# A change to a kernel

A Trainium2 kernel in raw Bass. Each change is traced through the code before it is run; then its result is given, and at the end why.

## The inputs

From the reference program:

~~~python
D_MODEL = 1024
BATCH = 1
SEQ = 512
DEPTH = 2
CHUNK = 64
N_MIXERS = 2
N_A = (DEPTH + 1) // 2
N_B = DEPTH // 2
N_HEADS_A = 16
HEAD_DIM_A = D_MODEL // N_HEADS_A
Q_BLOCK = 128
D_RNN = D_MODEL
N_BLOCKS_B = 8
BLOCK_B = D_RNN // N_BLOCKS_B
CONV_B = 4
LRU_C = 8.0
D_FF = 2816
CONV_F = 3
D_PLE = 256
LN_EPS = 1e-5
ALPHA = (2.0 * DEPTH) ** 0.25
BETA = (8.0 * DEPTH) ** -0.25
kernel_name = "fox_rglru_deepnorm_convffn_hybrid"
~~~

The reference program's inputs, by name, type and shape:

~~~text
x: float32 [1, 512, 1024]
p: float32 [2, 1, 512, 256]
a_w_in: float32 [1, 1024, 3088]
a_b_f: float32 [1, 16]
a_w_out: float32 [1, 1024, 1024]
b_w_in: float32 [1, 1024, 2048]
b_conv_w: float32 [1, 4, 1024]
b_conv_b: float32 [1, 1024]
b_w_a: float32 [1, 8, 128, 128]
b_b_a: float32 [1, 8, 128]
b_w_i: float32 [1, 8, 128, 128]
b_b_i: float32 [1, 8, 128]
b_lam: float32 [1, 1024]
b_w_out: float32 [1, 1024, 1024]
f_w_up: float32 [2, 1024, 5632]
f_conv_w: float32 [2, 3, 5632]
f_conv_b: float32 [2, 5632]
f_w_down: float32 [2, 2816, 1024]
ln1_g: float32 [2, 1024]
ln1_b: float32 [2, 1024]
ln2_g: float32 [2, 1024]
ln2_b: float32 [2, 1024]
ple_w: float32 [2, 256, 1024]
ple_gate_w: float32 [2, 1024, 1024]
ple_gate_b: float32 [2, 1024]
~~~

## The kernel

This version passes the check below. Parts that the changes do not touch are left out, as marked.

~~~python
from contextlib import ExitStack
import concourse.bass as bass
from concourse import mybir
F32 = mybir.dt.float32
F32R = mybir.dt.float32r
BF16 = mybir.dt.bfloat16
ALU = mybir.AluOpType
ACT = mybir.ActivationFunctionType
AX_X = mybir.AxisListType.X
P = 128
SEQ = 512
D_MODEL = 1024
DEPTH = 2
HEADS = 16
HEAD_DIM = D_MODEL // HEADS
D_FF = 2816
D_PLE = 256
CONV_F = 3
CONV_B = 4
LN_EPS = 1e-5
ALPHA = (2.0 * DEPTH) ** 0.25
KT = D_MODEL // P
FT = D_FF // P
PAIRS = HEADS // 2
QT = SEQ // P
UNIT = KT * P
TOGETHER = 5
OUT_TOGETHER = (5, 7)
SHIFT_TILES = 3
SLOTS = 4
TURN_AT = 2
FIRST_AT = (1, 1, 4, 5, 6)
SECOND_AT = (0, 0, 2, 3, 4)
PARTS_AT = 4
PLE_AT = (1, 3)
EMB_READ = (0, 3, 5, 6, 7, 8, 8, 8, 8, 8)
MASKED = -3.0e38
LOG1P_TERMS = [1.0 / (2 * n + 1) for n in range(9)]
COLS = {}
def _columns():
    at = 0
    for layer in range(DEPTH):
        for name, n in (("ln1_g", KT), ("ln1_b", KT), ("ln2_g", KT), ("ln2_b", KT), ("gate_b", KT),
                        ("conv", 2 * FT * (CONV_F + 1))):
            COLS[name, layer] = at
            at += n
    for name, n in (("rg_conv", KT * (CONV_B + 1)), ("rg_ba", KT), ("rg_bi", KT), ("rg_lam", KT)):
        COLS[name] = at
        at += n
    return at
N_COLS = _columns()
class Phase:
    def __init__(self, slots, iters, widths, first, filled, lead):
        self.slots, self.iters, self.widths, self.first, self.filled, self.lead = (
            slots, iters, widths, first, filled, lead)
    def unit(self, i, r):
        return i * len(self.slots) + (self.first + r)
    def fills(self, i, r):
        s = self.slots[r]
        return i * self.slots.count(s) + (self.filled[s] + self.slots[:r + 1].count(s))
    def slot_free(self, i, r):
        return i * len(self.slots) + (self.first + r + 1 + SLOTS - self.lead[r])
    def done(self, i, r):
        return i * len(self.slots) + (self.first + r + 1 + SLOTS)
def plan():
    whole = [UNIT]
    down = [8 * P, 7 * P, 7 * P]
    want = [("qkv", [0, 1, 2], PAIRS, whole), ("out0", [0, 1, 2, 3], 2, whole),
            ("up0", [0, 1, 2, 3], 2 * FT // 4, whole), ("down0", [0, 1, 2] * 2, KT // 2, down),
            ("ple0", [0, 1], 1, whole), ("gate0", [2, 3, 0, 1], 2, whole),
            ("rg", [2, 3, 0, 1], 2 * KT // 4, whole), ("out1", [2, 3, 0, 1], 2, whole),
            ("up1", [2, 3, 0, 1], 2 * FT // 4, whole), ("down1", [2, 3, 0] * 2, KT // 2, down),
            ("ple1", [2, 3], 1, whole), ("gate1", [0, 1, 2, 3], 2, whole)]
    phases, first, last, filled = {}, 0, [-SLOTS] * SLOTS, [0] * SLOTS
    for name, slots, iters, widths in want:
        lead = [SLOTS] * len(slots)
        before, at = list(filled), first
        for _ in range(iters):
            for r, s in enumerate(slots):
                lead[r] = min(lead[r], at - last[s])
                last[s] = at
                filled[s] += 1
                at += 1
        phases[name] = Phase(slots, iters, (widths * len(slots))[:len(slots)], first, before, lead)
        first = at
    return phases
def hybrid_trunk_kernel(nc, xT, pT, w_square, w_down, w_forget, b_forget, w_lru, columns, outT):
    phases = plan()
    with ExitStack() as ctx:
        def sem(name):
            return ctx.enter_context(nc.semaphore(name))
        start = (nc.sbuf_base + 63) // 64 * 64
        size = 207 * 1024
        ctx.enter_context(nc.sbuf_tensor("arena", [P, size // 4], F32))
        at = [start]
        def place(name, shape, dt, where=None):
            n = 4 if dt != BF16 else 2
            for k in shape[1:]:
                n *= k
            n = (n + 63) // 64 * 64
            where = at if where is None else where
            t = nc.alloc_sbuf_tensor_at(name, shape, dt, offset=where[0])
            where[0] += n
            assert where[0] <= start + size, name
            return t
# ... lines 106 to 171 left out
        a = [next_at]
        next_hi = place("next_hi", [P, KT, SEQ], F32R, a)
        next_lo = place("next_lo", [P, KT, SEQ], F32R, a)
        banks = [ctx.enter_context(nc.psum_tensor(f"bank{n}", [P, SEQ], F32)) for n in range(8)]
        c_dram = nc.dram_tensor("forget_rows", (HEADS, SEQ), F32, kind="Internal").ap()
# ... lines 177 to 181 left out
        consts_set = sem("consts_set")
        x_hi_ready, x_lo_ready = sem("x_hi_ready"), sem("x_lo_ready")
        mix_hi_ready, mix_lo_ready = sem("mix_hi_ready"), sem("mix_lo_ready")
        fg_done, fg_chan, fg_turned, fg_abs, fg_exp, fg_steps, fg_summed, fg_rows = (
# ... lines 186 to 193 left out
        o_read = sem("o_read")
        tile_read = {n: sem(f"{n}_read") for n in phases if n not in ("qkv", "rg")}
        part_sum, shift_done, shift_ready, parts_ready, sum_ready, mean_done, var_done, var_ready = (
            sem(n) for n in ("part_sum", "shift_done", "shift_ready", "parts_ready", "sum_ready", "mean_done",
# ... lines 198 to 207 left out
        lam_exp, lam_abs = sem("lam_exp"), sem("lam_abs")
        rg_first, rg_conv, rg_gates, rg_sig, rg_sqrt, rg_gelu, rg_y = (
            sem(n) for n in ("rg_first", "rg_conv", "rg_gates", "rg_sig", "rg_sqrt", "rg_gelu", "rg_y"))
        rg_x_read, rg_g_read, emb_done = sem("rg_x_read"), sem("rg_g_read"), sem("emb_done")
        stored = sem("stored")
        block = ctx.enter_context(nc.Block())
        def tail(widths, r):
            return sum(widths[:r % 3])
        def one(t, m):
            return t[:, m, :] if isinstance(m, int) else t[:, bass.ds(m, 1), :].rearrange("p a n -> p (a n)")
        def next_tiles(r):
            return ((), (0,), (1,), (2, 3))[r]
        @block.sync
        def _(sp):
# ... lines 222 to 224 left out
            for name, ph in phases.items():
                base = square_first[0]
                n = len(ph.slots)
                with sp.Fori(0, ph.iters) as i:
                    for r, s in enumerate(ph.slots):
                        sp.wait_ge(unit_split, ph.slot_free(i, r))
                        w = ph.widths[r]
                        if name.startswith("down"):
                            c = tail(ph.widths, r)
                            src = w_down[bass.ds(i * (n // 3) + (int(name[-1]) * KT + r // 3), 1), :, c:c + w]
                        else:
                            src = w_square[bass.ds(i * n + (base + r), 1), :, :]
                        sp.dma_start(stage[:, s, 0:w],
                                     src.rearrange("a p n -> (a p) n")).then_inc(unit_loaded[s], 16)
                    if name == "rg":
                        for half in range(2):
                            sp.wait_ge(rg_gates, i * 2 + (half + 1))
# ... lines 242 to 285 left out
        def _(pe):
            pe.sem_inc(unit_used, SLOTS)
            def unit_ready(ph, i, r):
                pe.wait_ge(unit_split, ph.done(i, r))
            def three(out, s, c, m_hi, m_lo, first, last):
                pe.matmul(out, w_hi[:, s, c:c + P], m_hi, start=first, stop=False)
                pe.matmul(out, w_hi[:, s, c:c + P], m_lo, start=False, stop=False)
                return pe.matmul(out, w_lo[:, s, c:c + P], m_hi, start=False, stop=last)
            def whole_tile(ph, i, r, bank, hi, lo, beside={}):
                unit_ready(ph, i, r)
                for k in range(KT):
                    if k - 1 in beside:
                        beside[k - 1]()
                    mm = three(banks[bank][:], ph.slots[r], k * P, hi[:, k, :], lo[:, k, :], k == 0, k == KT - 1)
                mm.then_inc(unit_used, 1)
            def norm_shift(n):
                pe.wait_ge(part_sum, n + 1)
                pe.matmul(banks[6][:], shift_of[:], part_total[:], start=True, stop=True).then_inc(shift_done, 1)
            def token_sums(c, src, weights, start, stop):
                for t in range(QT):
                    mm = pe.matmul(banks[6][:, c + t:c + t + 1], src[:, t * P:(t + 1) * P], weights,
                                   start=start and t == 0, stop=stop, skip_group_check=True)
                return mm
            def norm_parts(n, step):
                if step == 0:
                    pe.wait_ge(parts_ready, n + 1)
                    pe.matmul(banks[7][:], mean_of[:], total[:], start=True, stop=False)
                    token_sums(0, shift, less_shift[:], True, False)
                if step == 1:
                    token_sums(0, total, mean_of[:, 0:1], False, False)
                if step == 2:
                    token_sums(QT, squares, mean_of[:, 0:1], False, False)
            def norm_sums(n):
                pe.wait_ge(sum_ready, n + 1)
                pe.matmul(banks[7][:], mean_of[:], x[:, KT - 1, :], start=False, stop=True).then_inc(mean_done, 1)
                token_sums(0, x[:, KT - 1, :], mean_of[:, 0:1], False, True)
                pe.wait_ge(square_done, (n + 1) * KT)
                token_sums(QT, dist[:, (KT - 1) % 2, :], mean_of[:, 0:1], False, True).then_inc(var_done, 1)
            def norm_spread(n):
                for t in range(QT):
                    pe.wait_ge(diag_ready, n * QT + t + 1)
                    mm = pe.matmul(banks[6][:, t * P:(t + 1) * P], mean_of[:], dist[:, 0, t * P:(t + 1) * P],
                                   start=True, stop=True, skip_group_check=True)
                mm.then_inc(spread_done, 1)
# ... lines 330 to 335 left out
            def turn_forget():
                pe.wait_ge(consts_set, 1)
                pe.wait_ge(fg_chan, 1)
                for t in range(QT):
                    mm = pe.transpose(banks[6][:, t * HEADS:(t + 1) * HEADS], z_chan[:, t * P:(t + 1) * P],
                                      ident[0:HEADS, 0:HEADS])
                mm.then_inc(fg_turned, 1)
            def sum_forget():
                pe.wait_ge(fg_steps, 1)
                for t in range(QT):
                    mm = pe.matmul(banks[7][0:HEADS, t * P:SEQ], fg[:, 5, t * HEADS:(t + 1) * HEADS],
                                   up_to[:, 0:SEQ - t * P], start=(t == 0), stop=(t == QT - 1),
                                   skip_group_check=True)
                mm.then_inc(fg_summed, 1)
            qkv = phases["qkv"]
            S_AT = [(3, 384), (4, 0), (3, 0), (2, 0)]
            def project(j, r, bank, beside={}):
                whole_tile(qkv, j, r, bank, x_hi, x_lo, beside)
            def scores(j, h):
                pe.wait_ge(exp_ready, j * 8 + (h * 4))
# ... lines 356 to 367 left out
            PT_AT = [(5, 0), (6, 0), (5, 0), (5, 256)]
            def turn_probs(j, h, step):
                if step == 0:
                    pe.wait_ge(probs_ready, j * 2 + (h + 1))
                pe.wait_ge(pt_read, j * 6 + (h * 3 + max(step, 1)))
                for kt in ((0,), (1,), (2, 3))[step]:
                    bank, c = PT_AT[kt]
                    for t in range(kt, QT):
                        a0 = (t * (t + 1) // 2 + kt) * P
                        mm = pe.transpose(banks[bank][:, c + (t - kt) * P:c + (t - kt + 1) * P],
                                          probs[:, h, a0:a0 + P], ident[:])
                mm.then_inc(pt_done, 1)
            def sum_values(j, h, tiles):
                if h == 0 and tiles[0] == 0:
                    pe.wait_ge(vt_read, j + 1)
                for kt in tiles:
                    w, c0 = (QT - kt) * P, sum(QT - t for t in range(kt)) * P
                    pe.wait_ge(pt_read, j * 6 + (h * 3 + min(kt, 2) + 2))
                    mm = pe.matmul(banks[7][h * HEAD_DIM:(h + 1) * HEAD_DIM, kt * P:SEQ],
                                   v_tok[:, kt, h * HEAD_DIM:(h + 1) * HEAD_DIM], probs_t[:, c0:c0 + w],
                                   start=(kt == 0), stop=(kt == QT - 1), skip_group_check=True)
                if tiles[-1] == QT - 1:
                    mm.then_inc(pv_done, 1)
            def turn_values(j):
                pe.wait_ge(kv_read, j * 2 + 2)
                pe.wait_ge(o_read, j + 1)
                for t in range(QT):
                    mm = pe.transpose(banks[7][:, t * P:(t + 1) * P], v_chan[:, t * P:(t + 1) * P], ident[:])
                mm.then_inc(vt_done, 1)
            def head(j, h, at):
                steps = (lambda: turn_probs(j, h, 0), lambda: turn_probs(j, h, 1),
                         lambda: turn_probs(j, h, 2), lambda: sum_values(j, h, (0, 1)),
                         lambda: sum_values(j, h, (2, 3)))
                beside = {}
                for k, step in zip(at, steps):
                    beside.setdefault(k, []).append(step)
                return {k: (lambda todo=todo: [step() for step in todo]) for k, todo in beside.items()}
            pe.wait_ge(x_lo_ready, KT)
            project(0, 0, 0, {1: turn_forget})
            project(0, 1, 1, {3: sum_forget})
            pe.wait_ge(q_read, 1)
            project(0, 2, 0)
            with pe.Fori(1, PAIRS) as j:
                scores(j - 1, 0)
                pe.wait_ge(kv_read, j * 2)
                project(j, 0, 0, {TURN_AT: lambda: turn_values(j - 1)})
                scores(j - 1, 1)
                project(j, 1, 1, head(j - 1, 0, FIRST_AT))
                pe.wait_ge(q_read, j + 1)
                project(j, 2, 0, head(j - 1, 1, SECOND_AT))
            EARLY_OUT = [(k, r) for r in range(3) for k in range(KT - 1)]
            def early_out(r, beside):
                unit_ready(phases["out0"], 0, r)
                for k, _ in EARLY_OUT[:KT - 1]:
                    if r == 0:
                        pe.wait_ge(mix_lo_ready, k + 1)
                    three(banks[r][:], phases["out0"].slots[r], k * P, mix_hi[:, k, :], mix_lo[:, k, :],
                          k == 0, False)
                    if k in beside:
                        beside[k]()
            scores(PAIRS - 1, 0)
            pe.wait_ge(kv_read, PAIRS * 2)
            early_out(0, {TURN_AT: lambda: turn_values(PAIRS - 1)})
            scores(PAIRS - 1, 1)
            early_out(1, head(PAIRS - 1, 0, FIRST_AT))
            pe.wait_ge(exp_ready, PAIRS * 8)
            early_out(2, head(PAIRS - 1, 1, SECOND_AT))
            def square_phase(name, hi, lo, ready, count, together, wide, between=None, bank_free=None, started=(),
# ... lines 436 to 456 left out
                with pe.Fori(1, ph.iters) as i:
                    for r in range(4):
                        pe.wait_ge(tile_read[name], i * 4 + (r + 1))
                        whole_tile(ph, i, r, r, hi, lo, beside_last if r == 3 else {})
            def down_tile(name, layer, i, half, beside={}):
                ph = phases[name]
                pe.wait_ge(tile_read[name], i * 2 + (half + 1))
                k = 0
                for part in range(3):
                    r = half * 3 + part
                    unit_ready(ph, i, r)
                    for c in range(ph.widths[r] // P):
                        if k >= FT - 4:
                            pe.wait_ge(h_lo_ready, layer * FT + 2 + k + 1)
                        if k - 1 in beside:
                            beside[k - 1]()
                        mm = three(banks[half][:], ph.slots[r], c * P, h_hi[:, k, :], h_lo[:, k, :],
                                   k == 0, k == FT - 1)
                        k += 1
                    mm.then_inc(unit_used, 1)
            def down_rounds(name, layer, a, b):
                with pe.Fori(a, b) as i:
                    for half in range(2):
                        down_tile(name, layer, i, half)
            def ple_tiles(name, layer, a, b):
                ph = phases[name]
                for m in range(a, b):
                    r, c = m // 4, m % 4
                    if c == 0:
                        unit_ready(ph, 0, r)
                    pe.wait_ge(p_lo_ready, (layer + 1) * 2)
                    if m >= 4:
                        pe.wait_ge(tile_read[name], m - 3)
                    for k in range(2):
                        mm = three(banks[2 + m % 4][:], ph.slots[r], (c * 2 + k) * P, p_hi[:, k, :], p_lo[:, k, :],
                                   k == 0, k == 1)
                    mm.then_inc(emb_done, 1)
                    if c == 3:
                        pe.wait_ge(emb_done, layer * KT + m + 1)
                        pe.sem_inc(unit_used, 1)
                if b == KT:
                    pe.wait_ge(tile_read[name], KT - 2)
            def rest_of_layer(layer):
                square_phase(f"out{layer}", mix_hi, mix_lo, mix_lo_ready, layer * KT,
                             OUT_TOGETHER[layer], 4, lambda: norm_shift(2 * layer), rg_bank_free if layer else None, () if layer else EARLY_OUT,
                             {PARTS_AT + step: (lambda step=step: norm_parts(2 * layer, step)) for step in range(3)})
                norm_sums(2 * layer)
                norm_spread(2 * layer)
                square_phase(f"up{layer}", x_hi, x_lo, x_lo_ready, (layer * 3 + 1) * KT, KT, 3)
                pe.wait_ge(tile_read[f"up{layer}"], 4 + 2 * FT - 2)
                down_rounds(f"down{layer}", layer, 0, KT // 4)
                norm_shift(2 * layer + 1)
                down_rounds(f"down{layer}", layer, KT // 4, KT // 2 - 1)
                down_tile(f"down{layer}", layer, KT // 2 - 1, 0)
                down_tile(f"down{layer}", layer, KT // 2 - 1, 1,
                          {2 * KT - 4 + 2 * step: (lambda step=step: norm_parts(2 * layer + 1, step)) for step in range(3)})
                ple_tiles(f"ple{layer}", layer, 0, PLE_AT[0])
                norm_sums(2 * layer + 1)
                ple_tiles(f"ple{layer}", layer, PLE_AT[0], PLE_AT[1])
                norm_spread(2 * layer + 1)
                ple_tiles(f"ple{layer}", layer, PLE_AT[1], KT)
                square_phase(f"gate{layer}", x_hi, x_lo, x_lo_ready, (layer * 3 + 2) * KT, KT, 3)
            def rg_bank_free(r):
                pe.wait_ge((rg_x_read, rg_g_read)[r // 2], KT + 1 + r % 2)
            rest_of_layer(0)
            rg = phases["rg"]
            pe.sem_inc(rg_gates, 2)
            def rg_gate_products(i, half):
                pe.wait_ge(rg_conv, i * 2 + (half + 1))
                pe.wait_ge(lru_w_loaded[half], (i + 1) * 16)
                pe.wait_ge(rg_sig, i * 2 + (half + 1))
                pe.matmul(banks[4 + half * 2][:], w_ai[:, half, 0:P], conv_x[:, half, :], start=True, stop=True)
                pe.matmul(banks[5 + half * 2][:], w_ai[:, half, P:2 * P], conv_x[:, half, :], start=True,
                          stop=True).then_inc(rg_gates, 1)
            def rg_round(i, first):
                for r in range(4):
                    if first:
                        pe.wait_ge(tile_read["gate0"], 4 + KT - 3 + r)
                    if r == 0 and first:
                        pe.wait_ge(x_lo_ready, 3 * KT + 1)
                    pe.wait_ge((rg_x_read, rg_g_read)[r // 2], i * 2 + (r % 2 + 1))
                    whole_tile(rg, i, r, r, next_hi, next_lo,
                               {k: (lambda k=k: pe.wait_ge(x_lo_ready, 3 * KT + k + 2)) for k in range(KT - 1)}
                               if first and r == 0 else {})
                    if r == 2:
                        rg_gate_products(i, 0)
                        rg_gate_products(i, 1)
            rg_round(0, True)
            with pe.Fori(1, rg.iters) as i:
                rg_round(i, False)
            rest_of_layer(1)
        @block.vector
        def _(dve):
            def log1p_twice(q, e, den, q2, acc):
                dve.tensor_scalar(den, e, 2.0, None, ALU.add)
                dve.drain()
                dve.reciprocal(q2, den)
                dve.drain()
                dve.tensor_tensor(q, e, q2, ALU.mult)
                dve.drain()
                dve.tensor_tensor(q2, q, q, ALU.mult)
                dve.drain()
                dve.tensor_scalar(acc, q2, LOG1P_TERMS[-1], None, ALU.mult)
                dve.drain()
                for c in LOG1P_TERMS[-2:0:-1]:
                    dve.scalar_tensor_tensor(acc, acc, c, q2, ALU.add, ALU.mult)
                    dve.drain()
                dve.scalar_tensor_tensor(acc, acc, LOG1P_TERMS[0], q, ALU.add, ALU.mult)
                dve.drain()
            def norm_tile(n, m):
                xm = x[:, m, :]
                dve.tensor_tensor(dist[:, m % 2, :], xm, shift[:], ALU.subtract).then_inc(dist_ready, 1)
            def layer_norm(n, layer, g):
                def center(m):
                    dve.tensor_tensor(x[:, m, :], x[:, m, :], banks[7][:], ALU.subtract)
                dve.wait_ge(mean_done, n + 1)
                center(0)
                center(1)
                dve.wait_ge(var_done, n + 1)
                dve.tensor_copy(norm_stat[:, 0:QT], banks[6][:, 0:QT])
                dve.drain()
                dve.tensor_tensor(norm_stat[:, 0:QT], banks[6][:, 0:QT], norm_stat[:, 0:QT], ALU.mult)
                dve.drain()
                dve.tensor_tensor(norm_stat[:, QT:2 * QT], banks[6][:, QT:2 * QT], norm_stat[:, 0:QT],
                                  ALU.subtract).then_inc(var_ready, 1)
                center(2)
                dve.wait_ge(dev_ready, n + 1)
                dve.reciprocal(norm_stat[:, 0:QT], norm_stat[:, QT:2 * QT])
                dve.drain()
                for t in range(QT):
                    dve.tensor_scalar(dist[:, 0, t * P:(t + 1) * P], ident[:], norm_stat[:, t:t + 1],
                                      float(D_MODEL), ALU.mult, ALU.mult).then_inc(diag_ready, 1)
                center(3)
                dve.drain()
                dve.wait_ge(spread_done, n + 1)
                for m in range(KT + 1):
                    if m < KT:
                        c = COLS[g, layer] + m
                        dve.scalar_tensor_tensor(x[:, m, :], x[:, m, :], cols[:, c:c + 1], banks[6][:],
                                                 ALU.mult, ALU.mult).then_inc(scaled, 1)
                    if m + 4 < KT:
                        center(m + 4)
                    if m > 0:
                        dve.wait_ge(x_hi_ready, (x_round[0] * KT) + m)
                        dve.tensor_tensor(x_lo[:, m - 1, :], x[:, m - 1, :], x_hi[:, m - 1, :].bitcast(F32),
                                          ALU.subtract).then_inc(x_lo_ready, 1)
                    dve.drain()
                x_round[0] += 1
            x_round = [0]
            def residual_phase(name, n, per_round, units):
                ph = phases[name]
                def residual(i, r, add_from, add_to):
                    dve.wait_ge(unit_used, ph.done(i, (r + 1) * units - 1))
                    xm = x[:, bass.ds(i * per_round + r, 1), :].rearrange("p a n -> p (a n)") \
                        if not isinstance(i, int) else x[:, i * per_round + r, :]
                    dve.scalar_tensor_tensor(xm, xm, ALPHA, banks[r][:], ALU.mult,
                                             ALU.add).then_inc(tile_read[name], 1)
                    dve.drain()
                    if add_from is not None:
                        dve.tensor_tensor(add_to, add_from, xm, ALU.add)
                def add_square(m, first):
                    dve.wait_ge(square_done, n * KT + m + 1)
                    if first:
                        dve.tensor_copy(squares[:], dist[:, 0, :])
                    else:
                        dve.tensor_tensor(squares[:], squares[:], dist[:, m % 2, :], ALU.add)
                    dve.drain()
# ... lines 624 to 642 left out
            for m in range(KT):
                dve.wait_ge(x_hi_ready, m + 1)
                dve.tensor_tensor(x_lo[:, m, :], x[:, m, :], x_hi[:, m, :].bitcast(F32),
                                  ALU.subtract).then_inc(x_lo_ready, 1)
            x_round[0] = 1
            dve.wait_ge(fg_done, 1)
# ... lines 649 to 665 left out
            def queries(j):
                dve.wait_ge(unit_used, phases["qkv"].done(j, 0))
                dve.wait_ge(s_done, j * 2)
                for h in range(2):
                    dve.tensor_scalar(q_ext[0:HEAD_DIM, h, :], banks[0][h * HEAD_DIM:(h + 1) * HEAD_DIM, :],
                                      HEAD_DIM ** -0.5, None, ALU.mult)
                dve.drain()
                dve.sem_inc(q_read, 1)
            def maxima(j, h):
                dve.wait_ge(s_done, j * 2 + (h + 1))
                for t, (bank, c) in ((3, (2, 0)), (2, (3, 0)), (0, (3, 384)), (1, (4, 0))):
                    mx = dve.tensor_reduce(stat[:, h, t:t + 1], banks[bank][:, c:c + (t + 1) * P], AX_X, ALU.max,
                                           negate=True)
                    mx.then_inc(max_ready, 1)
            def normalise(j, h):
                dve.wait_ge(exp_ready, j * 8 + (h * 4 + 4))
                dve.reciprocal(stat[:, h, 8:12], stat[:, h, 4:8])
                dve.drain()
                for t in range(QT):
                    a0, w = t * (t + 1) // 2 * P, (t + 1) * P
                    nm = dve.tensor_scalar(probs[:, h, a0:a0 + w], probs[:, h, a0:a0 + w],
                                           stat[:, h, 8 + t:9 + t], None, ALU.mult)
                dve.drain()
                dve.sem_inc(probs_ready, 1)
            def mixed(j):
                dve.wait_ge(mix_hi_ready, j + 1)
                lo = mix_lo[:, bass.ds(j, 1), :].rearrange("p a n -> p (a n)")
                hi = mix_hi[:, bass.ds(j, 1), :].rearrange("p a n -> p (a n)")
                dve.tensor_tensor(lo, banks[7][:], hi.bitcast(F32), ALU.subtract)
                dve.drain()
                dve.sem_inc(mix_lo_ready, 1)
                dve.sem_inc(o_read, 1)
# ... lines 698 to 720 left out
            normalise(PAIRS - 1, 0)
            maxima(PAIRS - 1, 1)
            normalise(PAIRS - 1, 1)
            mixed(PAIRS - 1)
            def conv_ffn(layer):
                name = f"up{layer}"
                base = COLS["conv", layer]
                with dve.Fori(0, FT // 2) as i:
                    for half in range(2):
                        for part in (1, 0):
                            r = half * 2 + part
                            c = (i * 4 + r) * (CONV_F + 1) + base
                            t = tmp[:, r, :]
                            dve.wait_ge(conv_first, layer * 2 * FT + i * 4 + (half * 2 + (2 - part)))
                            dve.scalar_tensor_tensor(t[:, 1:SEQ], banks[r][:, 0:SEQ - 1], cols[:, bass.ds(c + 1, 1)],
                                                     t[:, 1:SEQ], ALU.mult, ALU.add)
                            dve.drain()
                            dve.scalar_tensor_tensor(t[:, 2:SEQ], banks[r][:, 0:SEQ - 2], cols[:, bass.ds(c, 1)],
                                                     t[:, 2:SEQ], ALU.mult, ALU.add).then_inc(conv_done, 1)
                            dve.wait_ge(conv_done, layer * 2 * FT + i * 4 + (half * 2 + (2 - part)))
                        dve.sem_inc(tile_read[name], 2)
                        n = layer * FT + i * 2 + (half + 1)
                        dve.wait_ge(gelu_done, n)
                        dve.tensor_tensor(tmp[:, half * 2, :], tmp[:, half * 2, :], tmp[:, half * 2 + 1, :],
                                          ALU.mult).then_inc(h_ready, 1)
                        dve.wait_ge(h_hi_ready, n)
                        lo = h_lo[:, bass.ds(i * 2 + half, 1), :].rearrange("p a n -> p (a n)")
                        hi = h_hi[:, bass.ds(i * 2 + half, 1), :].rearrange("p a n -> p (a n)")
                        dve.tensor_tensor(lo, tmp[:, half * 2, :], hi.bitcast(F32), ALU.subtract)\
                            .then_inc(h_lo_ready, 1)
            def embed(layer):
                for k in range(2):
                    dve.wait_ge(p_hi_ready, layer * 2 + k + 1)
                    dve.tensor_tensor(p_lo[:, k, :], p_in[:, k, :], p_hi[:, k, :].bitcast(F32),
                                      ALU.subtract).then_inc(p_lo_ready, 1)
            def gate(layer):
                last = layer == DEPTH - 1
                with dve.Fori(0, 2) as i:
                    for r in range(4):
                        m = i * 4 + r
                        xm = x[:, bass.ds(m, 1), :].rearrange("p a n -> p (a n)")
                        dve.wait_ge(gated, i * 4 + (layer * KT + r + 1))
                        dve.tensor_tensor(tmp[:, r, :], tmp[:, r, :],
                                          emb[:, bass.ds(m, 1), :].rearrange("p a n -> p (a n)"), ALU.mult)
                        dve.drain()
                        dve.tensor_tensor(xm, xm, tmp[:, r, :], ALU.add).then_inc(emb_added, 1)
                        dve.drain()
                        if not last:
                            for m in next_tiles(r):
                                dve.wait_ge(x_hi_ready, i * 4 + (x_round[0] * KT + m + 1))
                                dve.tensor_tensor(one(next_lo, i * 4 + m), one(x, i * 4 + m),
                                                  one(next_hi, i * 4 + m).bitcast(F32),
                                                  ALU.subtract).then_inc(x_lo_ready, 1)
                x_round[0] += not last
            def rest_of_layer(layer):
                residual_phase(f"out{layer}", 2 * layer, 4, 1)
                dve.sem_inc(tile_read[f"up{layer}"], 4)
                layer_norm(2 * layer, layer, "ln1_g")
                dve.sem_inc(tile_read[f"down{layer}"], 2)
                conv_ffn(layer)
                embed(layer)
                residual_phase(f"down{layer}", 2 * layer + 1, 2, 3)
                layer_norm(2 * layer + 1, layer, "ln2_g")
                gate(layer)
            dve.sem_inc(h_lo_ready, 2)
            dve.sem_inc(emb_added, 4)
            for layer in range(DEPTH):
                dve.sem_inc(tile_read[f"out{layer}"], 4)
            rest_of_layer(0)
            dve.sem_inc(rg_x_read, 2)
            def rg_convolve(i, half):
                c = (i * 2 + half) * (CONV_B + 1) + COLS["rg_conv"]
                dve.wait_ge(rg_first, i * 2 + (half + 1))
                for lag in range(1, CONV_B):
                    dve.scalar_tensor_tensor(conv_x[:, half, lag:SEQ], banks[half][:, 0:SEQ - lag],
                                             cols[:, bass.ds(c + (CONV_B - 1 - lag), 1)],
                                             conv_x[:, half, lag:SEQ], ALU.mult, ALU.add)
                    dve.drain()
                dve.sem_inc(rg_x_read, 1)
                dve.sem_inc(rg_conv, 1)
            def rg_input(i, half):
                dve.wait_ge(rg_sig, i * 2 + (half + 3))
                dve.tensor_tensor(gate_i[:, half, :], gate_i[:, half, :], conv_x[:, half, :], ALU.mult)
            def rg_scan(i, half):
                dve.wait_ge(rg_sqrt, i * 2 + (half + 1))
                dve.scalar_tensor_tensor(drive[:], decay[:, half, :], 1.0, half_t[:, half, :], ALU.add, ALU.mult)
                dve.drain()
                dve.tensor_tensor(drive[:], drive[:], gate_i[:, half, :], ALU.mult)
                dve.drain()
                dve.tensor_tensor_scan(state[:, half, :], decay[:, half, :], drive[:], 0.0, ALU.mult, ALU.add)
                dve.drain()
            def rg_output(i, half):
                dve.wait_ge(rg_gelu, i * 2 + (half + 1))
                dve.tensor_tensor(state[:, half, :], state[:, half, :], gelu_g[:, half, :],
                                  ALU.mult).then_inc(rg_y, 1)
            def rg_low(i, half):
                dve.wait_ge(mix_hi_ready, i * 2 + (half + 1 + KT))
                m = i * 2 + half
                dve.tensor_tensor(one(mix_lo, m), state[:, half, :], one(mix_hi, m).bitcast(F32),
                                  ALU.subtract).then_inc(mix_lo_ready, 1)
            with dve.Fori(0, KT // 2) as i:
                for step in (rg_convolve, rg_input, rg_scan, rg_output, rg_low):
                    for half in range(2):
                        step(i, half)
            rest_of_layer(1)
        @block.scalar
        def _(act):
            x_round = [0]
            def norm_squares(n):
                act.wait_ge(shift_done, n + 1)
                act.copy(shift[:], banks[6][:]).then_inc(shift_ready, 1)
                for m in range(KT):
                    act.wait_ge(dist_ready, n * KT + m + 1)
                    act.activation(dist[:, m % 2, :], dist[:, m % 2, :], ACT.Square).then_inc(square_done, 1)
            def layer_norm(n, layer, b, beside=None):
                act.wait_ge(var_ready, n + 1)
                act.activation(norm_stat[:, QT:2 * QT], norm_stat[:, QT:2 * QT], ACT.Sqrt,
                               bias=LN_EPS).then_inc(dev_ready, 1)
                if beside is not None:
                    beside(-1)
                for m in range(KT):
                    c = COLS[b, layer] + m
                    act.wait_ge(scaled, n * KT + m + 1)
                    act.activation(x_hi[:, m, :], x[:, m, :], ACT.Identity, bias=cols[:, c:c + 1])
                    act.activation(x[:, m, :], x[:, m, :], ACT.Identity,
                                   bias=cols[:, c:c + 1]).then_inc(x_hi_ready, 1)
                    if beside is not None:
                        beside(m)
            act.dma_start(wf[:], w_forget).then_inc(fg_w_loaded, 16)
            act.dma_start(bf[:], b_forget).then_inc(fg_w_loaded, 16)
            for n in range(KT // 4, KT // 2):
                act.dma_start(x[:, 2 * n:2 * n + 2, :], xT[:, 2 * n:2 * n + 2, :]).then_inc(x_loaded[n], 16)
            act.dma_start(cols[:], columns).then_inc(cols_loaded, 16)
            for m in range(KT):
                if m % 2 == 0:
# ... lines 856 to 867 left out
            def keys(j, scored):
                act.wait_ge(unit_used, phases["qkv"].done(j, 1))
                if scored:
                    act.wait_ge(s_done, j * 2)
                act.dma_start(k_ext[HEAD_DIM:HEAD_DIM + 1, :, :],
                              c_dram.rearrange("(j h) n -> j h n", h=2)[bass.ds(j, 1), :, :]).then_inc(row_loaded, 16)
                for h in range(2):
                    act.copy(k_ext[0:HEAD_DIM, h, :], banks[1][h * HEAD_DIM:(h + 1) * HEAD_DIM, :])
                act.drain()
                act.sem_inc(kv_read, 1)
            def values(j, turned):
                act.wait_ge(unit_used, phases["qkv"].done(j, 2))
                if turned:
                    act.wait_ge(vt_done, j)
                act.copy(v_chan[:], banks[0][:]).then_inc(kv_read, 1)
            def token_values(j):
                act.wait_ge(vt_done, j + 1)
                act.copy(v_tok[:].rearrange("p t c -> p (t c)"), banks[7][:]).then_inc(vt_read, 1)
            def exponentials(j, h, weighed):
                if weighed:
                    act.wait_ge(pt_done, j * 6 - (3 - h * 3))
                for n, (t, (bank, c)) in enumerate(((3, (2, 0)), (2, (3, 0)), (0, (3, 384)), (1, (4, 0)))):
                    act.wait_ge(max_ready, j * 8 + (h * 4 + max(n + 1, 3 if n in (1, 2) else 0)))
                    a0, w = t * (t + 1) // 2 * P, (t + 1) * P
                    act.activation(probs[:, h, a0:a0 + w], banks[bank][:, c:c + w], ACT.Exp,
                                   bias=stat[:, h, t:t + 1], accum_out=stat[:, h, 4 + t:5 + t])
                    act.drain()
                    act.sem_inc(exp_ready, 1)
            def turned_probs(j, h, weighed):
                for step, (bank, a0, w) in enumerate(((5, 0, 512), (6, 512, 384), (5, 896, 384))):
                    act.wait_ge(pt_done, j * 6 + (h * 3 + step + 1))
                    if step == 0 and weighed:
                        act.wait_ge(pv_done, j * 2 + h)
                    act.copy(probs_t[:, a0:a0 + w], banks[bank][:, 0:w]).then_inc(pt_read, 1)
            def outputs(j):
                act.wait_ge(pv_done, j * 2 + 2)
                act.copy(mix_hi[:, bass.ds(j, 1), :].rearrange("p a n -> p (a n)"), banks[7][:])\
                    .then_inc(mix_hi_ready, 1)
            def attend(j, j_next, project_it, first):
                exponentials(j, 0, not first)
                token_values(j)
                exponentials(j, 1, not first)
                turned_probs(j, 0, not first)
                if project_it:
                    keys(j_next, True)
                turned_probs(j, 1, True)
                outputs(j)
                if project_it:
                    values(j_next, True)
            act.sem_inc(pt_read, 1)
            keys(0, False)
            values(0, False)
            attend(0, 1, True, True)
            with act.Fori(2, PAIRS) as j:
                attend(j - 1, j, True, False)
            attend(PAIRS - 1, None, False, False)
            def conv_ffn(layer):
                name = f"up{layer}"
                base = COLS["conv", layer]
                with act.Fori(0, FT // 2) as i:
                    for half in range(2):
                        act.wait_ge(unit_used, phases[name].done(i, half * 2 + 1))
                        act.wait_ge(h_lo_ready, i * 2 + (layer * FT + half + 1))
                        for part in (1, 0):
                            r = half * 2 + part
                            c = (i * 4 + r) * (CONV_F + 1) + base
                            act.activation(tmp[:, r, :], banks[r][:], ACT.Identity, bias=cols[:, bass.ds(c + 3, 1)],
                                           scale=cols[:, bass.ds(c + 2, 1)]).then_inc(conv_first, 1)
                        act.wait_ge(conv_done, i * 4 + (layer * 2 * FT + half * 2 + 1))
                        act.activation(tmp[:, half * 2 + 1, :], tmp[:, half * 2 + 1, :],
                                       ACT.Gelu_apprx_tanh).then_inc(gelu_done, 1)
                        act.wait_ge(h_ready, i * 2 + (layer * FT + half + 1))
                        act.copy(h_hi[:, bass.ds(i * 2 + half, 1), :].rearrange("p a n -> p (a n)"),
                                 tmp[:, half * 2, :]).then_inc(h_hi_ready, 1)
            def embedding_input(layer):
                act.wait_ge(unit_used, phases[f"up{layer}"].done(2 * FT // 4 - 1, 3))
                act.wait_ge(h_lo_ready, layer * FT + 2 + FT)
                act.dma_start(p_in[:], pT[layer]).then_inc(p_loaded, 16)
                act.wait_ge(p_loaded, 16 * (layer + 1))
                for k in range(2):
                    act.copy(p_hi[:, k, :], p_in[:, k, :]).then_inc(p_hi_ready, 1)
            def embedding(layer, a, b):
                for m in range(a, b):
                    act.wait_ge(emb_done, layer * KT + m + 1)
                    act.copy(emb[:, m, :], banks[2 + m % 4][:]).then_inc(tile_read[f"ple{layer}"], 1)
            def gate(layer):
                name = f"gate{layer}"
                with act.Fori(0, 2) as i:
                    for r in range(4):
                        act.wait_ge(unit_used, phases[name].done(i, r))
                        act.wait_ge(emb_added, i * 4 + (layer * KT + r + 1))
                        act.activation(tmp[:, r, :], banks[r][:], ACT.Sigmoid,
                                       bias=cols[:, bass.ds(i * 4 + (COLS["gate_b", layer] + r), 1)])\
                            .then_inc(gated, 1)
                        act.drain()
                        act.sem_inc(tile_read[name], 1)
                        if layer < DEPTH - 1:
                            for m in next_tiles(r):
                                act.wait_ge(emb_added, i * 4 + (4 + layer * KT + m + 1))
                                act.copy(one(next_hi, i * 4 + m), one(x, i * 4 + m)).then_inc(x_hi_ready, 1)
            def rest_of_layer(layer):
                norm_squares(2 * layer)
                layer_norm(2 * layer, layer, "ln1_b")
                conv_ffn(layer)
                embedding_input(layer)
                norm_squares(2 * layer + 1)
                act.sem_inc(tile_read[f"gate{layer}"], 4)
                layer_norm(2 * layer + 1, layer, "ln2_b",
                           lambda m: embedding(layer, EMB_READ[m + 1], EMB_READ[m + 2]))
                gate(layer)
            rest_of_layer(0)
            act.wait_ge(lam_abs, 2)
            act.sem_inc(rg_sig, 2)
            act.sem_inc(rg_g_read, 2)
            rg = phases["rg"]
            def col(c):
                return cols[:, c:c + 1] if isinstance(c, int) else cols[:, bass.ds(c, 1)]
            def rg_blocks(i, reused):
                if reused:
                    act.wait_ge(rg_y, i * 2)
                for half in range(2):
                    c = (i * 2 + half) * (CONV_B + 1) + COLS["rg_conv"]
                    act.wait_ge(unit_used, rg.done(i, half))
                    act.activation(conv_x[:, half, :], banks[half][:], ACT.Identity, bias=col(c + CONV_B),
                                   scale=col(c + (CONV_B - 1))).then_inc(rg_first, 1)
                for half in range(2):
                    m = i * 2 + half
                    act.wait_ge(rg_gates, m + 3)
                    act.activation(gate_r[:, half, :], banks[4 + half * 2][:], ACT.Sigmoid,
                                   bias=col(m + COLS["rg_ba"]))
                    act.activation(gate_i[:, half, :], banks[5 + half * 2][:], ACT.Sigmoid,
                                   bias=col(m + COLS["rg_bi"]))
                    act.drain()
                    act.sem_inc(rg_sig, 1)
                for half in range(2):
                    at = bass.ds(i * 2 + half, 1) if not isinstance(i, int) else slice(half, half + 1)
                    act.activation(decay[:, half, :], gate_r[:, half, :], ACT.Exp, scale=lam4[:, 0, at])
                    act.activation(half_t[:, half, :], gate_r[:, half, :], ACT.Tanh, scale=lam4[:, 5, at])
                act.drain()
                for half in range(2):
                    act.activation(half_t[:, half, :], half_t[:, half, :], ACT.Sqrt).then_inc(rg_sqrt, 1)
                for half in range(2):
                    act.wait_ge(unit_used, rg.done(i, 2 + half))
                    act.activation(gelu_g[:, half, :], banks[2 + half][:], ACT.Gelu_apprx_tanh).then_inc(rg_gelu, 1)
                    act.drain()
                    act.sem_inc(rg_g_read, 1)
                for half in range(2):
                    act.wait_ge(rg_y, i * 2 + (half + 1))
                    act.copy(one(mix_hi, i * 2 + half), state[:, half, :]).then_inc(mix_hi_ready, 1)
            rg_blocks(0, False)
            with act.Fori(1, rg.iters) as i:
                rg_blocks(i, True)
            rest_of_layer(1)
def _tiles(w):
    k, n = w.shape[0] // P, w.shape[1] // P
    return w.reshape(k, P, n, P).transpose(2, 1, 0, 3).reshape(n, P, k * P)
def _per_channel(v):
    return v.reshape(-1, P).T
def kernel(**inputs):
    import numpy as np
    import concourse.bacc as bacc
    from concourse.bass_utils import run_bass_kernel_spmd
    g = {k: np.asarray(v) for k, v in inputs.items()}
    w_in = g["a_w_in"][0]
    q, k, v = (_tiles(w_in[:, n * D_MODEL:(n + 1) * D_MODEL]) for n in range(3))
    square = [t for j in range(PAIRS) for t in (q[j], k[j], v[j])] + list(_tiles(g["a_w_out"][0]))
    def rest(layer):
        up = _tiles(g["f_w_up"][layer])
        out = [up[half * FT + j] for j in range(FT) for half in range(2)]
        ple = _tiles(g["ple_w"][layer])
        out += [np.concatenate([ple[4 * n + c] for c in range(4)], axis=1) for n in range(2)]
        return out + list(_tiles(g["ple_gate_w"][layer]))
    square += rest(0)
    rg = _tiles(g["b_w_in"][0])
    square += [rg[part * KT + 2 * i + half] for i in range(KT // 2) for part in range(2) for half in range(2)]
    square += list(_tiles(g["b_w_out"][0])) + rest(1)
    columns = []
    for layer in range(DEPTH):
        for name in ("ln1_g", "ln1_b", "ln2_g", "ln2_b", "ple_gate_b"):
# ... lines 1047 to 1066 left out
    ins = [nc.dram_tensor(n, a.shape, F32, kind="ExternalInput").ap() for n, a in arrays.items()]
    out = nc.dram_tensor("outT", (KT, P, SEQ), F32, kind="ExternalOutput").ap()
# ... lines 1069 to 1072 left out
~~~

## The check

Each version is built for the chip and then run in the instruction-level simulator with its race detector on. The run must end, and the outputs must be finite and agree with the reference within bounds. A version can fail by a data race, a semaphore race, a deadlock, NaN or inf, wrong values, a read of memory that it has not written, or a refusal by the build. The simulator fills memory that was never written with NaN and refuses most reads of bytes that still belong to an earlier tile.

## Change 1, to the kernel above

~~~diff
--- before.py
+++ after.py
@@ -32,6 +32,7 @@
 FIRST_AT = (1, 1, 4, 5, 6)
 SECOND_AT = (0, 0, 2, 3, 4)
 PARTS_AT = 4
+GATES_AT = (2, 7)
 PLE_AT = (1, 3)
 EMB_READ = (0, 3, 5, 6, 7, 8, 8, 8, 8, 8)
 MASKED = -3.0e38
@@ -535,12 +536,12 @@
                     if r == 0 and first:
                         pe.wait_ge(x_lo_ready, 3 * KT + 1)
                     pe.wait_ge((rg_x_read, rg_g_read)[r // 2], i * 2 + (r % 2 + 1))
-                    whole_tile(rg, i, r, r, next_hi, next_lo,
-                               {k: (lambda k=k: pe.wait_ge(x_lo_ready, 3 * KT + k + 2)) for k in range(KT - 1)}
-                               if first and r == 0 else {})
+                    beside = {}
+                    if first and r == 0:
+                        beside = {k: (lambda k=k: pe.wait_ge(x_lo_ready, 3 * KT + k + 2)) for k in range(KT - 1)}
                     if r == 2:
-                        rg_gate_products(i, 0)
-                        rg_gate_products(i, 1)
+                        beside = {GATES_AT[half]: (lambda half=half: rg_gate_products(i, half)) for half in range(2)}
+                    whole_tile(rg, i, r, r, next_hi, next_lo, beside)
             rg_round(0, True)
             with pe.Fori(1, rg.iters) as i:
                 rg_round(i, False)
@@ -783,11 +784,11 @@
                 layer_norm(2 * layer + 1, layer, "ln2_g")
                 gate(layer)
             dve.sem_inc(h_lo_ready, 2)
+            dve.sem_inc(rg_x_read, 2)
             dve.sem_inc(emb_added, 4)
             for layer in range(DEPTH):
                 dve.sem_inc(tile_read[f"out{layer}"], 4)
             rest_of_layer(0)
-            dve.sem_inc(rg_x_read, 2)
             def rg_convolve(i, half):
                 c = (i * 2 + half) * (CONV_B + 1) + COLS["rg_conv"]
                 dve.wait_ge(rg_first, i * 2 + (half + 1))
@@ -975,10 +976,10 @@
                 layer_norm(2 * layer + 1, layer, "ln2_b",
                            lambda m: embedding(layer, EMB_READ[m + 1], EMB_READ[m + 2]))
                 gate(layer)
+            act.sem_inc(rg_sig, 2)
+            act.sem_inc(rg_g_read, 2)
             rest_of_layer(0)
             act.wait_ge(lam_abs, 2)
-            act.sem_inc(rg_sig, 2)
-            act.sem_inc(rg_g_read, 2)
             rg = phases["rg"]
             def col(c):
                 return cols[:, c:c + 1] if isinstance(c, int) else cols[:, bass.ds(c, 1)]
~~~

### Trace

1. Hunks in diff order.
 - Constants: adds `GATES_AT = (2, 7)`.
 - PE `rg_round`: the two `rg_gate_products` calls leave their place after the r == 2 tile and become entries of a `beside` dict passed to `whole_tile`. Touches banks 2 and 4 to 7, `w_ai`, `conv_x`, `rg_conv`, `lru_w_loaded`, `rg_sig`, `rg_gates`.
 - DVE: `dve.sem_inc(rg_x_read, 2)` moves ahead of `rest_of_layer(0)`.
 - ACT: `act.sem_inc(rg_sig, 2)` and `act.sem_inc(rg_g_read, 2)` move ahead of `rest_of_layer(0)` and of the `lam_abs` wait.

2. `GATES_AT` is indexed by half, so at r == 2 the dict is {2: product(i, 0), 7: product(i, 1)}. The lambda binds `half=half`, so each key keeps its own half; `i` and `rg_gate_products` are in scope.

3. When does `whole_tile` call these? Its lines are `for k in range(KT):` and `if k - 1 in beside: beside[k - 1]()`. With KT = 8, k runs 0 to 7 and k - 1 runs -1 to 6.
 - k = 0: key -1, absent.
 - k = 3: key 2, product(i, 0) is issued.
 - k = 7: key 6, absent.
 - Key 7 would need k = 8, which does not occur. After the loop comes only `mm.then_inc(unit_used, 1)`; nothing flushes the remaining keys.
 The other dict, `for k in range(KT - 1)`, has keys 0 to 6 and is called in full. So product(i, 1) is never issued in any round.

4. Who waits for product(i, 1)? It carries a `.then_inc(rg_gates, 1)`, and `pe.sem_inc(rg_gates, 2)` starts the count at 2. Round 0 therefore ends at 3 instead of 4. On ACT, `rg_blocks(0, False)` has `act.wait_ge(rg_gates, m + 3)`: half 0 needs 3 and is met; half 1 has m = 1 and needs 4.

5. Can a later round supply the fourth increment? product(1, 0) waits `rg_conv` for 1*2 + 1 = 3. `rg_convolve(0, 0)` and (0, 1) bring it to 2; the third needs `rg_first` >= 3, an ACT increment in `rg_blocks(1, True)`, behind the stuck wait. Before that, PE at i = 1, r = 2 waits `rg_g_read` for 3, and ACT's count is still the initial 2, since its next `act.sem_inc(rg_g_read, 1)` is also behind the stuck wait. PE does reach round 1: at i = 0, r = 3 it needs `rg_g_read` 2, met; at i = 1, r = 0 and 1 it needs `rg_x_read` 3 and 4, met by the two convolutions. It stops at r = 2. DVE stops in `rg_input(0, 1)`, which waits `rg_sig` for 4 and sees 3. SP's printed wait at i = 1, half 1 asks `rg_gates` for 4 as well. Every engine on this path is closed off, on every schedule.

6. Does product(0, 0) itself get through inside tile 2? It needs `rg_conv` 1, from DVE after `rg_first` 1, from ACT after `unit_used` reaches `rg.done(0, 0)`, which tile 0 gives. `lru_w_loaded[0]` needs 16; SP's printed waits at i = 0 ask `rg_gates` for 1 and 2, met by the initial 2. The load lines themselves are left out. `rg_sig` needs 1, met. Its outputs are banks 4 and 5 while bank 2's group is open; `first_mm` clears only its own bank's bits by the Trainium skill's PSUM page, so tile 2's partial sum survives.

7. Does the earlier `rg_x_read` prime free banks 0 and 1 too soon? The first round also waits `tile_read["gate0"]` for 4 + 8 - 3 + r = 9 + r. ACT raises it after a drain following each sigmoid read, so 9 means gate tile i = 1, r = 0 has left bank 0; 10, 11, 12 cover banks 1, 2, 3. That ordering does not use the moved increment. No earlier printed wait on `rg_x_read` exists; `rg_bank_free` is used for layer 1, asking for 9 or 10.

8. Does the earlier `rg_sig` prime let a product overwrite banks 4 to 7 while layer 0 still reads them? The product waits `rg_conv`, raised by DVE after draining and after `rg_first`, which ACT increments after its layer-0 embedding reads and gate. DVE's own reads of banks 6 and 7 precede `rg_convolve` with drains. The chain holds without the old placement.

9. Does `rg_g_read` early matter? Banks 2 and 3 in round 0 are held by the `gate0` counts 11 and 12. The `lam_abs` wait still stands before `rg_blocks` reads `lam4`. The moved increments stay on their own engines, before those engines' later increments, so no wait gains a second ambiguous source.

10. Ranking: the certain fault is key 7 of `GATES_AT`, outside the reachable range -1 to 6. It leaves `rg_gates` at 3 while ACT needs 4 in the first recurrent round, before banks 6 and 7 are read there. The moved primes show no fault in the printed lines. Bank 6 is never read stale, because the wait blocks first. The forecast is a hang with ACT, DVE, PE and SP all waiting in the rg phase.

Verdict before the run: it deadlocks (chance of passing: 2 in 100).

### Result

The version deadlocked.

~~~text
DeadlockException: Deadlock detected!
simulate(): machine quiescent with 9 timeline(s) still parked — deadlock:
  Core 0: ACT waits for PE, PE waits for ACT.
  The program has branches, so an instruction said to be still to come may never run.
  Core 0: ACT is stuck at I-6431 (Activation, kernel.py:997): rg_gates (Sem181) is 3 and must be >= 4. PE I-3194 (Matmult, kernel.py:530) would add 1, but comes 13 instructions after I-3175, where PE is stuck.
  Core 0: PE is stuck at I-3175 (RegisterAlu, just before kernel.py:292): rg_g_read (Sem187) is 2 and must be >= 3. ACT I-6444 (Drain, just before kernel.py:1012) would add 1, but comes 14 instructions after I-6431, where ACT is stuck; 3 more instructions would add to it.
  Core 0: DVE is stuck at I-5306 (TensorTensor, kernel.py:804): rg_sig (Sem182) is 3 and must be >= 4. ACT I-6433 (Drain, just before kernel.py:1005) would add 1, but comes 2 instructions after I-6431, where ACT is stuck; 2 more instructions would add to it.
  Core 0: SP is stuck at I-6943 (FusedRegOps, just before kernel.py:243): rg_gates (Sem181) is 3 and must be >= 4. PE I-3194 (Matmult, kernel.py:530) would add 1, but comes 13 instructions after I-3175, where PE is stuck.
  Core 0: PL is stuck at I-6982 (FusedRegOps, just before kernel.py:280): unit_loaded2 (Sem102) i
~~~

## Trying a fix

Steps 3 to 5 already found it: ACT at rg_gates 3 of 4 lacks product(0, 1). PE at rg_g_read 2 of 3, DVE at rg_sig 3 of 4 and SP follow; the PL line is cut. The second key must be at most 6, keeping both products inside the tile.

~~~diff
--- before.py
+++ after.py
@@ -33,5 +33,5 @@
 SECOND_AT = (0, 0, 2, 3, 4)
 PARTS_AT = 4
-GATES_AT = (2, 7)
+GATES_AT = (2, 6)
 PLE_AT = (1, 3)
 EMB_READ = (0, 3, 5, 6, 7, 8, 8, 8, 8, 8)
~~~

Key 6 is called at k = 7, so each round adds two to rg_gates and ACT gets its 4. The waits now inside tile 2 need only tiles 0 and 1, the previous round and the lru load, so no cycle shows. Banks 4 to 7 lie apart from bank 2. The remaining risk is a race that the early increments or the left-out lines bring and the hang hid; rg_conv and gate0 appear to order those reuses. Chance of passing: 90 in 100.

The patched version passed the check.

The run confirms that key 6 is called, that both products are issued in every round, and that the moved increments pass the race detector; the patched version was not run on a chip. The patch cures the fault. It keeps every part of the change and gives up only the position after the tile's last product, which key 7 named. Another place to mend is `whole_tile`, with a call of the leftover key after its loop.

## Why change 1 failed

The deciding rule comes from the code: the work of a `beside` entry passed to `whole_tile` exists in the program only if its key lies in the range that the loop of `whole_tile` looks up. Before the change, two direct calls of `rg_gate_products` after the tile issued both products whatever that range was.

A chip would hang too, because the instruction is absent from the program and the waits cannot be met; the Trainium skill's page on debugging hangs names an unsatisfiable set of semaphore waits as a cause. Not run on a chip.

The trace in hindsight. The forecast was right. Step 3 decided it by listing the keys visited, and the counts of steps 4 and 5 are those of the message.

Step 6 left the `lru_w_loaded` loads open because their lines are left out; the count of 3 in the message shows that product(0, 0) was issued and completed. The patched version keeps the moved increments and passes, which settles steps 7 to 9 for the checker.

To carry over. When work is attached to loop positions through a dictionary, compare every key with the exact range that the loop looks up, here -1 to KT - 2, and list the waits that depend on any entry never called.
